# A change to a kernel

A Trainium2 kernel in Tile. Each change is traced through the code before it is run; then its result is given, and at the end why.

## The inputs

From the reference program:

~~~python
D_MODEL = 1024
BATCH = 1
SEQ = 1024
DEPTH = 1
CHUNK = 64
N_ATTN_HEADS = 8
HEAD_DIM = 64
ATTN_WIDTH = N_ATTN_HEADS * HEAD_DIM
CONV_GROUPS = 8
CONV_WIDTH_CH = 512
CONV_K = 3
Q_BLOCK = 128
FFN_HIDDEN = int(math.ceil(8 * D_MODEL / 3 / 256) * 256)
RMS_EPS = 1e-6
_COLS = [ATTN_WIDTH, ATTN_WIDTH, ATTN_WIDTH, N_ATTN_HEADS,
         CONV_WIDTH_CH, CONV_WIDTH_CH, CONV_WIDTH_CH,
         D_MODEL, D_MODEL]
IN_COLS = sum(_COLS)
_SPLITS = list(np.cumsum(_COLS)[:-1])
kernel_name = "hybrid_shortconv_fox_sandwich_block"
_drawn_inputs = setup_inputs
def setup_inputs(seed: int = 0) -> dict:
    key = jax.random.key(seed)
    ks = jax.random.split(key, 12)
    f32 = jnp.float32
    def nrm(k, shape, fan_in):
        return jax.random.normal(k, shape, f32) * (fan_in ** -0.5)
    def gain(k):
        return 1.0 + 0.05 * jax.random.normal(k, (DEPTH, D_MODEL), f32)
    return {
        "x": jax.random.normal(ks[0], (BATCH, SEQ, D_MODEL), f32),
        "norm_mix_pre": gain(ks[1]),
        "norm_mix_post": gain(ks[2]),
        "w_in": nrm(ks[3], (DEPTH, D_MODEL, IN_COLS), D_MODEL),
        "b_f": 2.0 + 0.5 * jax.random.normal(ks[4], (DEPTH, N_ATTN_HEADS), f32),
        "conv_w": nrm(ks[5], (DEPTH, CONV_K, CONV_WIDTH_CH), CONV_K),
        "w_branch": nrm(ks[6], (DEPTH, 2, ATTN_WIDTH, D_MODEL), ATTN_WIDTH),
        "w_out": nrm(ks[7], (DEPTH, D_MODEL, D_MODEL), D_MODEL),
        "norm_ffn_pre": gain(ks[8]),
        "norm_ffn_post": gain(ks[9]),
        "w_gate_up": nrm(ks[10], (DEPTH, D_MODEL, 2 * FFN_HIDDEN), D_MODEL),
        "w_down": nrm(ks[11], (DEPTH, FFN_HIDDEN, D_MODEL), FFN_HIDDEN),
    }
def setup_inputs(seed=0):
    import zlib
    import numpy as np
    out = dict(_drawn_inputs(seed))
    spreads = {}
    factors = {}
    for name, (base, spread) in spreads.items():
        noise = np.random.default_rng([zlib.crc32(name.encode()), seed]).standard_normal(out[name].shape)
        drawn = base * np.exp(spread * noise) if base else spread * noise
        out[name] = __import__('jax').numpy.asarray(drawn.astype(out[name].dtype))
    for name, factor in factors.items():
        out[name] = (out[name] * factor).astype(out[name].dtype)
    return out
~~~

## The kernel

This version passes the check below. Parts that the changes do not touch are left out, as marked.

~~~python
from collections import defaultdict, deque
from contextlib import ExitStack
from types import SimpleNamespace
import concourse.bass as bass
import concourse.tile as tile
from concourse import mybir
from concourse.masks import make_identity, make_upper_triangular
from concourse._compat import with_exitstack
F32 = mybir.dt.float32
F32R = mybir.dt.float32r
AF = mybir.ActivationFunctionType
ALU = mybir.AluOpType
PSUM = bass.MemoryType.PSUM
DRAM = bass.MemoryType.DRAM
P = 128
S = 1024
D = 1024
KT = D // P
ST = S // P
NC = 512
H = 8
# ... lines 22 to 32 left out
VF = AW + H
TAIL = 4
NPRE = 10
B11, B21, B22, T1, T2, T3, T4 = range(7)
@with_exitstack
def block_kernel(
# ... lines 39 to 44 left out
    b_f: bass.AP,
# ... lines 46 to 53 left out
):
    n1, n2 = slice(0, NC), slice(NC, S)
    engines = ("tensor", "vector", "scalar", "gpsimd", "sync")
    strict = [()]
    class InOrder:
        def __init__(self, name):
            self.name, self.engine = name, getattr(bass_nc, name)
        def __getattr__(self, name):
            def call(*args, **kw):
                ins = getattr(self.engine, name)(*args, **kw)
                if self.name in strict[0] and ins is not None:
# ... lines 65 to 77 left out
    def pool(name, bufs=1, side="left", space=None):
        kw = dict(name=name, bufs=bufs)
        if space is not DRAM:
            kw["reuse_waits"] = "tile"
        if space is not None:
# ... lines 83 to 88 left out
    def f32(ap):
        return ap.bitcast(F32)
    def add(o, a, b):
        nc.vector.tensor_tensor(o, a, b, op=ALU.add)
    def sub(o, a, b):
        nc.vector.tensor_tensor(o, a, b, op=ALU.subtract)
    def mul(o, a, b):
        nc.vector.tensor_tensor(o, a, b, op=ALU.mult)
    def copy(o, a):
        nc.scalar.activation(o, a, AF.Copy)
    def split(hi, lo, src):
        copy(hi, src)
        sub(lo, src, f32(hi))
# ... lines 102 to 107 left out
    cpool, _ = pool("const")
    stat, _ = pool("stat", 4, side="right")
    dpool, _ = pool("dram", space=DRAM)
# ... lines 111 to 125 left out
    bf = cpool.tile([P, H], F32, name="bf")
    ff = cpool.tile([P, ST, H], F32, name="ff")
    gcol = cpool.tile([P, KT], F32, name="gcol")
# ... lines 129 to 138 left out
    def bcast_row(row, p, **kw):
        g = p.tile([P, row.shape[-1]], F32, **kw)
        nc.sync.dma_start(g, row.partition_broadcast(P))
        return g
    def st_tile(name, w=1):
        return stat.tile([P, w], F32, tag=name, name=name)
    def rms_scale(ssq, rest=None, tile_=st_tile, w=1, between=None):
        va, sq, r0 = (tile_(n, w) for n in ("va", "sq", "r0"))
        eps = -0.5 * EPS if rest is None else rest[1]
        nc.vector.tensor_scalar(va, ssq, -0.5 / D, eps, op0=ALU.mult, op1=ALU.add)
        if rest is None:
            nc.scalar.activation(sq, va, AF.Sqrt, scale=-2.0)
        else:
            nc.scalar.activation(sq, ssq, AF.Sqrt, scale=1.0 / D, bias=rest[0])
        if between:
            between()
        nc.vector.reciprocal(r0, sq)
        t0, r1 = (tile_(n, w) for n in ("t0", "r1"))
        if w == 1:
            nc.vector.scalar_tensor_tensor(t0, r0, va, r0, op0=ALU.mult, op1=ALU.mult)
        else:
            mul(t0, r0, va)
            mul(t0, t0, r0)
        nc.vector.scalar_tensor_tensor(r1, t0, 1.5, r0, op0=ALU.add, op1=ALU.mult)
        return r1
    zp, z_close = pool("z", side="right")
    def z_tile(name, dt=F32, w=S):
        return zp.tile([P, S], dt, tag="z", name=name, bufs=2)[:, :w]
    h_pool, h_close = pool("h1", side="right")
    def h_pair(name, shape):
        return [h_pool.tile(shape, F32R, name=f"{name}{t}") for t in "hl"]
    hB11 = h_pair("hB11", [P, 4, NC])
    hT12 = h_pair("hT12", [P, 2, 4, NC])
    hB21 = h_pair("hB21", [P, 4, NC])
    hT34 = h_pair("hT34", [P, 2, 4, NC])
    hB22 = h_pair("hB22", [P, 4, NC])
    ax, ax_close = pool("ax", side="right")
    ap, ap_close = pool("a")
    av, av_close = pool("av")
    psa, psa_close = pool("psa", 4, space=PSUM)
    def load_x(st):
        xt = ax.tile([P, D], F32, tag="x", name="xt", bufs=3)
        rows = x2d[st * P : (st + 1) * P, :]
        for c in (n1, n2) if st == 0 else (slice(0, D),):
            nc.sync.dma_start(xt[:, c], rows[:, c])
        return xt
    wrs = []
    def b12_tile():
        return ap.tile([P, NC + P], F32, tag="b12", name="b12", bufs=2)
    def load_wv():
        k = len(wrs)
        if k < 4:
            wr = ax.tile([P, VF], F32, tag="wr", name="wr", bufs=4)
        else:
            wr = b12_tile()[:, :VF] if k < 6 else z_tile("wr", w=VF)
        nc.sync.dma_start(wr, win[k * P : (k + 1) * P, C_V : C_V + VF])
        wrs.append(wr)
    strict[0] = engines
    gm = ax.tile([P, D], F32, name="gm")
# ... lines 198 to 208 stand in the diff
    wvl = av.tile([P, KT, VF], F32R, name="wvl")
    def vs_tile():
        return av.tile([P, VF], F32, tag="vs", name="vs", bufs=2)
    for _ in range(2):
        vs_tile()
    spin = psa.tile([P, 2, NC], F32, tag="pv", name="spin", bufs=2)
    zero = ap.tile([P, 4, P], F32R, tag="b12h", name="zero", bufs=2)
    nc.vector.memset(f32(zero), 0.0)
    sub(mask, tri, ident)
    nc.vector.tensor_scalar(mask, mask, BIG, None, op0=ALU.mult)
    def spins(n):
        for _ in range(n):
            nc.tensor.matmul(
                spin[:, 0, :], zero[:, 0, :], zero.rearrange("p a b -> p (a b)"),
                start=True, stop=True,
            )
# ... lines 225 to 231 stand in the diff
        copy(wvh[:, k, :], wrs[k])
    def wv_low(k):
        sub(wvl[:, k, :], wrs[k], f32(wvh[:, k, :]))
    def norm_sum(st):
        xt = xq.popleft()
        hn = ap.tile([P, D], F32, tag="hn", name="hn", bufs=2)
        ssq = st_tile("ssq")
        nc.scalar.activation(hn, xt, AF.Square, accum_out=ssq)
        return xt, hn, ssq
    def norm_rest(st, xt, hn, rs):
        nc.vector.scalar_tensor_tensor(hn, xt, rs, gm, op0=ALU.mult, op1=ALU.mult)
        if st + 3 < ST:
            xq.append(load_x(st + 3))
        return hn
# ... lines 246 to 256 stand in the diff
            for k in range(4):
# ... lines 258 to 293 stand in the diff
        b12l = ap.tile([P, 4, P], F32R, tag="b12l", name="b12l", bufs=2)
        split(b12h, b12l, tps[0])
        bot = [t[:, :, ss] for t in hB22]
        split(*bot, tps[1])
        copy(b12, tps[0])
        def rest():
            t12, t34 = (
                z_tile(n).rearrange("p (t k s) -> p t k s", t=2, k=4) for n in ("t12", "t34")
            )
            sub(t12[:, 0], b12, hraw[:, 0:4, ss])
            sub(t12[:, 1], tps[1], t12[:, 0])
            sub(t34[:, 0], tps[1], b12)
            sub(t34[:, 1], hraw[:, 4:8, ss], t12[:, 1])
            split(*(t[:, :, :, ss] for t in hT12), t12)
# ... lines 308 to 331 stand in the diff
            src = ops[k // 4]
            for n in range(2):
                cs = slice(n * hv, (n + 1) * hv)
                mm3(
                    pv[:, n, :hv],
                    (src[0][:, k % 4, :], src[1][:, k % 4, :]),
                    (wvh[:, k, cs], wvl[:, k, cs]),
                    k == 0,
                    k == KT - 1,
                )
        v_out(st, pv)
    flast = []
    def v_out(st, pv):
        vs = vs_tile()
        copy(vs.rearrange("p (n c) -> p n c", n=2), pv[:, :, :hv])
        nc.gpsimd.dma_start(v_dram[st * P : (st + 1) * P, :], vs[:, :AW])
        flast.append((st, vs))
        if st:
            for t, x in flast:
                add(ff[:, t, :], x[:, AW:VF], bf)
            flast.clear()
    xt = xq.popleft()
    hn = ap.tile([P, D], F32, tag="hn", name="hn", bufs=2)
    s2, part = st_tile("s2", 2), [st_tile("nm") for _ in range(2)]
    for n, c in enumerate((n1, n2)):
        nc.scalar.activation(hn[:, c], xt[:, c], AF.Square, accum_out=s2[:, n : n + 1])
        if n == 0:
            for o, by in zip(part, (1.0, -0.5)):
                nc.vector.tensor_scalar(
# ... lines 361 to 399 stand in the diff
            hn = norm(st + 2)
        if st + 3 == ST:
            ax_close()
            w0, w0_close = pool("w0", side="right")
            def w0_tile(tag, dt=F32R):
                return w0.tile([P, KT, P], dt, tag=tag, name=tag, bufs=1)
            r0, h0, l0 = w0_tile("r0", F32), w0_tile("h0"), w0_tile("l0")
# ... lines 407 to 413 stand in the diff
    wpool, _ = pool("w")
    def flat(t):
        return t.rearrange("p a b -> p (a b)")
    def kblk(t):
        return t.rearrange("p (a b) -> p a b", b=P)
    def wtile(tag, bufs, dt=F32, shape=(P, KT, P)):
        return wpool.tile(list(shape), dt, tag=tag, name=tag, bufs=bufs)
    def raw_t():
        return wtile("raw", 3)
    def hi_t():
        return wtile("hi", 4, F32R)
    def lo_t():
        return wtile("lo", 3, F32R)
    def s4_t():
        return wtile("s4", 1, F32, (P, 4, P))
    def s4h_t():
        return wtile("s4h", 2, F32R, (P, 4, P))
    def s4l_t():
        return wtile("s4l", 2, F32R, (P, 4, P))
    def kmaj(src):
        return src.rearrange("(k p) m -> p k m", p=P)
    LO, UP = slice(0, 4), slice(4, 8)
    def prep_first(src1, there=None):
        if there is None:
            r1 = raw_t()
            nc.sync.dma_start(r1, kmaj(src1))
            h1, l1 = hi_t(), lo_t()
            split(h1, l1, r1)
        else:
            r1, h1, l1 = there
        return dict(A11=(h1[:, LO], l1[:, LO]), A12=(h1[:, UP], l1[:, UP])), r1
    def rest_steps(src2, r1):
        r2 = raw_t()
        nc.sync.dma_start(r2, kmaj(src2))
        yield
        a11, a12, a21, a22 = r1[:, LO], r1[:, UP], r2[:, LO], r2[:, UP]
        sx = wtile("sx", 1)
        s2, s3 = sx[:, LO], sx[:, UP]
        sub(s3, a11, a21)
        s1 = a21
        add(s1, a21, a22)
        sub(s2, s1, a11)
        s4 = s4_t()
        sub(s4, a12, s2)
        yield
        hx, lx = hi_t(), lo_t()
        split(hx, lx, sx)
        yield
        h2, l2 = hi_t(), lo_t()
        split(h2, l2, r2)
        yield
        h4, l4 = s4h_t(), s4l_t()
        split(h4, l4, s4)
# ... lines 467 to 471 left out
    def prep_rest(src2, r1):
# ... lines 473 to 477 left out
        sub(s3, a11, a21)
        s1 = a21
        add(s1, a21, a22)
        sub(s2, s1, a11)
        hx, lx = hi_t(), lo_t()
        split(hx, lx, sx)
        h2, l2 = hi_t(), lo_t()
        split(h2, l2, r2)
        s4 = s4_t()
        sub(s4, a12, s2)
        h4, l4 = s4h_t(), s4l_t()
        split(h4, l4, s4)
# ... lines 490 to 517 left out
    def strassen_first(w, hb, psp, tmp):
# ... lines 519 to 521 left out
        copy(p1, b1)
        prod(b1, w["A12"], hb[B21], False)
        return b1, p1
    def strassen(w, hb, psp, tmp, p1=None, steps=None):
        def add_(*args):
            if steps is None:
                return add(*args)
            strict[0] = ("vector",)
            add(*args)
            strict[0] = ()
            next(steps)
        b1 = None
        if p1 is None:
# ... lines 535 to 537 left out
            copy(p1, b1)
# ... lines 539 to 545 left out
        if b1 is not None:
# ... lines 547 to 555 left out
    def wo_steps(k):
# ... lines 557 to 564 left out
        strict[0] = ("vector",)
        nc.vector.tensor_copy(h[:, 0], b[:, 1])
        sub(a[:, 0], a[:, 1], a[:, 0])
        sub(a[:, 1], b[:, 1], a[:, 1])
        sub(h[:, 1], b[:, 1], f32(h[:, 0]))
        for t in range(2):
            nc.gpsimd.dma_start(w22_dram[t, k], f32(h[:, t]))
        sub(b[:, 1], b[:, 1], a[:, 0])
        sub(b[:, 0], b[:, 0], b[:, 1])
        strict[0] = ()
        for n, t in enumerate(both):
            yield
            h = flat(w0_tile("h0")).rearrange("p (a b) -> p a b", a=2)
            copy(h, t)
            strict[0] = ("vector",)
            sub(t.bitcast(F32R), t, f32(h))
            strict[0] = ()
# ... lines 582 to 584 left out
    class Pairs:
        def __init__(self, srcs, prep=None):
            self.srcs = deque(srcs)
            self.q = deque()
            self.prep = prep or prep_pair
# ... lines 590 to 595 left out
        def later(self):
# ... lines 597 to 600 left out
            for _ in range(4):
                next(g)
            strict[0] = ("vector",)
            self.q.append(next(g))
            strict[0] = ()
# ... lines 606 to 608 left out
    cs_ = t0_.tile([P, H, ST], F32, name="cs_")
    for _ in range(2):
        t0_.tile([P, 2 * ST], F32, tag="rsum", name="rsum", bufs=2)
# ... lines 612 to 624 left out
    pairs = Pairs([(wcols(a), wcols(b)) for _, _, a, b in jobs[2:]])
    def forget_sums():
        tmp = s4_t().rearrange("p a b -> p (a b)").rearrange("p (n s h) -> n p s h", n=8, s=ST)
# ... lines 628 to 631 left out
        nc.vector.scalar_tensor_tensor(na, ff, -1.0, ff, op0=ALU.mult, op1=ALU.min)
# ... lines 633 to 640 left out
        sub(d1, ea, d1)
        ru = ft("ru")
        nc.vector.reciprocal(ru, u1)
        mul(d1, d1, ru)
        add(ln, ln, d1)
        logf = ft("logf")
        nc.vector.scalar_tensor_tensor(logf, ff, 0.0, ln, op0=ALU.min, op1=ALU.subtract)
        pre = ft("pre")
        nc.gpsimd.memset(pre[:, 0, :], 0.0)
        for st in range(1, ST):
            add(pre[:, st, :], pre[:, st - 1, :], logf[:, st - 1, :])
        return logf, pre
    def forget_store(logf, pre):
        cps = bank(psm, "cps")[:, : ST * H].rearrange("p (s h) -> p s h", s=ST)
# ... lines 655 to 658 left out
        nc.tensor.transpose(ctp[: H * ST, :], cs_.rearrange("p h s -> p (h s)"), ident)
        cT = t_(pp, "so")[: H * ST, :P]
        nc.vector.tensor_copy(cT, ctp[: H * ST, :])
        nc.gpsimd.dma_start(c_dram.rearrange("h (s p) -> (h s) p", p=P), cT)
    def cb_of(j, e, again=False):
        key = j, e, again
        if key not in cbs:
            if j % 2 and not again:
                cbs[key] = t1.tile([P, S], F32, tag="cb", name="cb", bufs=2)
            else:
                cbs[key] = rows4[:, e]
            nc.sync.dma_start(cbs[key], c_dram[2 * j + e].partition_broadcast(P))
# ... lines 671 to 681 left out
    def split_q(j, c):
        qq, (qh, ql, _, _) = qks[j][0], stacks[j]
        nc.scalar.activation(qh[:, c], qq[:, c], AF.Copy, scale=-0.125)
        return lambda: nc.vector.scalar_tensor_tensor(
            ql[:, c], qq[:, c], -0.125, f32(qh[:, c]), op0=ALU.mult, op1=ALU.subtract
        )
    def split_k(j, c):
        _, _, kh, kl = stacks[j]
        copy(kh[:, c], f32(kl[:, c]))
        if c.stop == S:
            return lambda: sub(kl, f32(kl), f32(kh))
    def load_v(j):
        if j:
            t = t1.tile([P, ST, P], F32, tag="v", name="v", bufs=2)
        else:
            t = z_tile("v0").rearrange("p (s c) -> p s c", c=P)
# ... lines 698 to 701 left out
    def qk(j, i):
# ... lines 703 to 705 left out
        sps = [pss.tile([P, 2, NC], F32, tag="S", name="sp", bufs=2) for _ in range(1 + wide)]
        parts = [(0, n // 2), (n // 2, n)] if wide else [(0, n)]
        qi = slice(i * P, (i + 1) * P)
        for b, (k0, k1) in enumerate(parts):
            for x, (q_, k_) in enumerate(((qh, kh), (qh, kl), (ql, kh))):
                for e in range(2):
                    r = slice(e * HD, (e + 1) * HD)
# ... lines 713 to 730 left out
    def p_tile(t, e):
        if (t, e) not in ps_:
            if t == 1:
                ps_[t, e] = flat(wtile("sx", 1) if e else raw_t())
            else:
                ps_[t, e] = (
                    t1.tile([P, S], F32, tag="p", name="pt", bufs=2) if t % 2 else rows4[:, 2 + e]
# ... lines 738 to 760 left out
    def expo(t, i, e):
        c = e * ST + i
        pt = p_cols(t, i, e)
        nc.scalar.activation(
            pt, pt, AF.Exp, bias=nms.pop((t, i, e)), scale=-1.0,
            accum_out=rsums[steps[t][0]][:, c : c + 1],
        )
    def turn_bank(t, e, half, engine):
        n = sum(i + 1 for i in steps[t][1])
        ks = range(4 * half, min(4 * half + 4, n))
        if not ks:
            return
        if (t, e) not in ptTs:
            ptTs[t, e] = (
                t1.tile([P, ST, P], F32, tag="pT", name="ptT", bufs=4)
# ... lines 776 to 778 left out
        if (t, e, half) == (NU - 1, 1, 0):
            tps = kblk(pst.tile([P, NC], F32, tag="mb", name="tps"))
        else:
            tps = pss.tile([P, 4, P], F32, tag="T", name="tps", bufs=2)
        for k in ks:
            nc.tensor.transpose(
                tps[:, k - ks[0], :], ps_[t, e][:, k * P : (k + 1) * P], ident
            )
        o, a = ptTs[t, e][:, ks[0] : ks[-1] + 1, :], tps[:, : len(ks), :]
        def drain():
            if engine == "ACT":
                copy(o, a)
# ... lines 791 to 797 left out
    def step_qk(t):
        j, rows_ = steps[t]
        if j not in rsums:
            rsums[j] = t0_.tile([P, 2 * ST], F32, tag="rsum", name="rsum", bufs=2)
        for i in rows_:
            sps[t, i] = qk(j, i)
    def last_pair(w):
# ... lines 805 to 808 left out
        all_ = slice(0, S)
# ... lines 810 to 812 left out
        copy(c21, ma)
# ... lines 814 to 851 left out
    h1b = [hB11, hB21, hB22]
    for hh, hl in (hT12, hT34):
        h1b += [(hh[:, b], hl[:, b]) for b in range(2)]
    for ij, (kind, j, _, _) in enumerate(jobs):
# ... lines 856 to 859 left out
        if ij < 2:
            if ij == 0:
                strict[0] = ("vector", "scalar", "sync")
                heads = [
                    prep_first(wcols(a), t) for (_, _, a, _), t in zip(jobs, ((r0, h0, l0), None))
# ... lines 865 to 868 left out
                for n, (w, _) in enumerate(heads):
# ... lines 870 to 874 left out
                    copy(p1, b1)
# ... lines 876 to 884 left out
                strict[0] = ()
            (w, r1), (c11, p1, _) = heads[ij], firsts[ij]
# ... lines 887 to 889 left out
            _, c12, c21, c22 = strassen(w, h1b, psm, pp, p1)
# ... lines 891 to 901 left out
        else:
            w = pairs.get()
            psm_close()
            strict[0] = engines
            pss, pss_close = pool("pss", space=PSUM)
            c11, c12, c21, c22 = last_pair(w)
        if kind == "qk":
            so = c11
            if ij > 1:
                so = pp.tile([P, NC], F32, tag="so", name="so")
                copy(so, c11)
            for r, c, t in ((0, n1, so), (0, n2, c12), (1, n1, c21), (1, n2, c22)):
                nc.gpsimd.dma_start(qk_dram[j][r, :, c], t)
        elif kind == "z":
            zt = z_tile("zt")
            mul(zt[:, n1], c21, c11)
            mul(zt[:, n2], c12, c22)
            zts[j] = zt
        elif kind == "gb":
            for m, parts in ((j, (c11, c12)), (j + 1, (c21, c22))):
                zt = zts.pop(m)
                for n in range(2):
                    o = n * NC
                    ot = pp.tile([P, NC], F32, tag="so", name="ot")
                    nc.vector.tensor_scalar(
                        ot, zt[:, o : o + NC], cw[:, 2, m : m + 1], None, op0=ALU.mult
                    )
                    for t in (1, 0):
                        lag = 2 - t
                        c = slice(0 if n else lag, NC)
                        nc.vector.scalar_tensor_tensor(
                            ot[:, c], zt[:, o + c.start - lag : o + NC - lag],
                            cw[:, t, m : m + 1], ot[:, c], op0=ALU.mult, op1=ALU.add,
                        )
                    mul(ot, ot, parts[n])
                    nc.gpsimd.dma_start(ya_dram[m][:, o : o + NC], ot)
        else:
            so = c11
            strict[0] = ()
# ... lines 941 to 945 left out
            for r, c, t in ((0, n1, so), (0, n2, c12), (1, n1, c21), (1, n2, c22)):
# ... lines 947 to 951 left out
    um = um_pool.tile([P, KT, S], F32, name="um")
# ... lines 953 to 956 left out
    def halves_of(n, name="y"):
        return [
            yq.tile([P, 4, NC], F32R, tag=f"y{t}{n}", name=f"{name}{t}{n}", bufs=1) for t in "hl"
# ... lines 960 to 963 left out
    t1, t1_close = pool("att1")
    for _ in range(2):
        t1.tile([P, S], F32, tag="p", name="pt", bufs=2)
    strict[0] = engines
    yas = {}
    def load_ya(n, m):
# ... lines 970 to 972 left out
        for x in range(2):
            nc.sync.dma_start(yr[:, x], ya_dram[m + x][:, (n1, n2)[n]])
            yas[n, m + x] = yr[:, x]
    def halve(hi, lo, src):
        copy(hi, src)
        return lambda: sub(lo, src, f32(hi))
# ... lines 979 to 987 left out
    def load_sg(d):
        for n, ns in enumerate((n1, n2)):
# ... lines 990 to 995 left out
    def branch_a(d, n, psp, tag):
        ns = (n1, n2)[n]
# ... lines 998 to 1002 left out
        for k in range(4):
# ... lines 1004 to 1007 left out
            yield None if k < 3 else lambda: mul(um[:, d, ns], sgs[d, n], ps)
# ... lines 1009 to 1016 left out
    def inverse(j, part=None):
        n = ST if part is None else ST // 2
        o = (part or 0) * n
        invs[j] = st_tile("ri", 2 * ST)[:, : 2 * n].rearrange("p (e i) -> p e i", e=2)
# ... lines 1021 to 1023 left out
    def inverse_rows(j, psp, tag, bufs=1, part=None):
        n = ST if part is None else ST // 2
        o = slice((part or 0) * n * P, ((part or 0) + 1) * n * P)
        tr = psp.tile([P, 4, P], F32, tag=tag, name="tr", bufs=bufs)[: 2 * n, 0, :]
        nc.tensor.transpose(tr, invs[j].rearrange("p e i -> p (e i)"), ident)
        def drain():
            rT = t1.tile([2 * ST, P], F32, tag="rT", name="rT", bufs=2)[: 2 * n]
# ... lines 1031 to 1036 left out
            for e in range(2):
                nc.sync.dma_start(
                    rb[e * HD : (e + 1) * HD, :], ri_dram[j][e, o].partition_broadcast(HD)
                )
            if part is None:
                rbs[j, 0], rbs[j, 1] = rb[:, n1], rb[:, n2]
            else:
                rbs[j, part] = rb
        return drain
    po = [None]
    def pv_pair(t):
        j, rows_ = steps[t]
        k0 = 0
        for i in rows_:
# ... lines 1051 to 1062 left out
            if i % 4 == 0:
                copy(
# ... lines 1065 to 1067 left out
    def divide(j, n):
        ns = (n1, n2)[n]
        mul(yb[:, j, ns], yb[:, j, ns], rbs[j, n])
# ... lines 1071 to 1090 left out
    cuts, at = defaultdict(list), defaultdict(list)
    for j, parts in (
        (1, ((2, "k", n1), (3, "k", n2), (4, "q", n2), (7, "q", n1))),
        (2, ((9, "k", n1), (10, "k", n2), (10, "q", n2), (13, "q", n1))),
        (3, ((14, "k", n1), (15, "q", n1), (16, "k", n2), (17, "q", n2))),
    ):
        cuts[parts[0][0]].append(do(qk_tiles, j))
        for t, what, c in parts:
            cuts[t].append(do(split_q if what == "q" else split_k, j, c))
# ... lines 1100 to 1107 left out
    at[2].append(do(q_load, 1))
    for t, j in ((7, 2), (13, 3)):
        at[t] += [do(load_kv, j), do(q_load, j)]
    for t, n, m in ((2, 0, 0), (3, 0, 2), (3, 1, 0), (7, 1, 2)):
        at[t].append(do(load_ya, n, m))
    for d, t in enumerate((2, 6, 8, 11, 13, 17, 20, 23)):
        at[t].append(do(load_wa, d))
    for d, t in enumerate((3, 6, 10, 11, 15, 17, 21, 24)):
        at[t].append(do(load_sg, d))
    at[18] += [do(cb_of, 3, 0, True), do(cb_of, 3, 1, True)]
    for k in range(4):
        at[19].append(do(load_wb, k))
    rows = {9: (0, None), 14: (1, None), 20: (2, None), 22: (3, 0)}
    for t, (j, part) in rows.items():
        at[t - 1].append(do(inverse, j, part))
        for n in range(2) if part is None else ():
            at[t + 2 + n * (j < 2)].append(do(divide, j, n))
    at[NU].append(do(divide, 3, 0))
    load_kv(1)
    for t in range(2, NU + 2):
        turned = None
# ... lines 1129 to 1133 left out
        if t == NU:
            early = [m for m in (next(fill) for _ in range(units.pop(t))) if m]
        if 6 < t <= NU:
            pv_pair(t - 2)
        if t in rows:
            turned = inverse_rows(rows[t][0], pst, "mb", part=rows[t][1])
# ... lines 1140 to 1149 left out
        if turned:
            turned()
# ... lines 1152 to 1160 left out
        muls = [m for m in (next(fill, None) for _ in range(units.get(t, 0))) if m]
# ... lines 1162 to 1181 left out
        for f in lows + muls + at.pop(t, []):
            f()
    assert not at and not cuts and next(fill, None) is None, (at, cuts)
# ... lines 1185 to 1190 left out
    def yb_split(n, ks):
        ns = (n1, n2)[n]
        for k in ks:
            split(yb2[n][0][:, k, :], yb2[n][1][:, k, :], yb[:, k, ns])
    for m in branch_a(KT - 1, 0, psm, "mm"):
        pass
    for n in range(2):
        nc.scalar.activation(sgs[KT - 1, n], sgs[KT - 1, n], AF.Sigmoid)
    m()
    yb2 = [halves_of(0)]
    for m in branch_a(KT - 2, 1, psm, "mm"):
# ... lines 1202 to 1204 left out
    for m in branch_a(KT - 1, 1, psm, "mm"):
# ... lines 1206 to 1211 left out
    strict[0] = ()
    yb_close()
    wo_pool, wo_close = pool("wo", side="right")
    def wide_op(p, name, n=1):
        shape = [P, 4, NC] if n == 1 else [P, n, 4, NC]
        return [p.tile(shape, F32R, tag=f"{name}{t}", name=f"{name}{t}", bufs=1) for t in "hl"]
# ... lines 1218 to 1233 left out
    def um_of(p):
        s0, s1 = (slice((2 * p + t) * P, (2 * p + t + 1) * P) for t in range(2))
        return um[:, :, s0], um[:, :, s1]
    def halves(hi, lo, src):
        copy(hi, src)
        return lambda: sub(lo, src, f32(hi))
# ... lines 1240 to 1245 left out
    def um_sums(p):
        a1, a2 = um_of(p)
        sx = wtile("sx", 1)
        sub(sx[:, UP], a1[:, LO], a2[:, LO])
        add(a2[:, LO], a2[:, LO], a2[:, UP])
        sub(sx[:, LO], a2[:, LO], a1[:, LO])
# ... lines 1252 to 1261 left out
    def um_4(p, sx):
        s4 = s4_t()
        sub(s4, um_of(p)[0][:, UP], sx[:, LO])
        h4, l4 = s4h_t(), s4l_t()
        return dict(S4=(h4, l4)), halves(h4, l4, s4)
    def from_raw():
        return tuple(raw_t().bitcast(F32R) for _ in range(2))
    ops0 = {}
    def um_ops0():
        w, low = um_first(0, from_raw)
        low()
        ops0.update(w)
        sx = um_sums(0)
        w, low = um_x(sx, lambda: (raw_t().bitcast(F32R), lo_t()))
# ... lines 1276 to 1280 left out
        return low, low2, low4
    for n in range(2):
        ns = slice(n * NC, (n + 1) * NC)
        for d in range(KT):
            ds_ = slice(d * P, (d + 1) * P)
            sg = sg_tile()
            nc.sync.dma_start(sg, sg_dram[d][1, :, ns])
            if d == KT - 1:
                strict[0] = ("scalar",)
                nc.scalar.activation(sg, sg, AF.Sigmoid)
                strict[0] = ()
# ... lines 1292 to 1298 left out
            mul(sg, sg, ps)
            add(um[:, d, ns], um[:, d, ns], sg)
            if n == 0 and d < 4:
                op, half = (w11, w21)[d // 2], slice(d % 2 * 2, d % 2 * 2 + 2)
                split(
                    op[0][:, half], op[1][:, half],
                    load_wo(d * 2, n1),
# ... lines 1306 to 1322 left out
    nc.sync.dma_start(gcol, norm_ffn_pre[0].rearrange("(k p) -> p k", p=P))
    strict[0] = engines
    nc.scalar.activation(warm, ones[:, 0:1], AF.Sqrt)
    for low in lows:
        low()
    class Rows:
        def __init__(self, p):
            self.p = p
            self.s2 = es_tile("s2", 4)
            self.c, self.hn = {}, {}
# ... lines 1333 to 1338 left out
        def scale(self, between=None):
            ssq = es_tile("ssq")
            add(ssq, self.s2[:, 0:2], self.s2[:, 2:4])
            self.rs = rms_scale(ssq, None, es_tile, 2, between)
        def load_g(self):
            self.gpo = flat(raw_t() if self.p < 3 else wtile("sx", 1))
            nc.sync.dma_start(self.gpo, norm_mix_post[0].partition_broadcast(P))
# ... lines 1346 to 1348 left out
        def load_x(self, tiles):
            self.x = tiles
            for t, x in enumerate(tiles):
                nc.sync.dma_start(x, kblk(x2d[self.rows(t), :]))
        def rows(self, t):
            return slice((2 * self.p + t) * P, (2 * self.p + t + 1) * P)
        def residual(self, *ts):
            if 0 in ts:
                self.x2 = [z_tile("x2") for _ in range(2)]
            for t in ts:
                for n, ns in enumerate((n1, n2)):
                    nc.vector.scalar_tensor_tensor(
                        self.x2[t][:, ns], self.c[t, n], self.rs[:, t : t + 1],
                        self.gpo[:, ns], op0=ALU.mult, op1=ALU.mult,
                    )
                    if self.x[t] is None:
# ... lines 1365 to 1367 left out
                if self.x[t] is not None:
                    add(kblk(self.x2[t]), kblk(self.x2[t]), self.x[t])
        def squares(self, *ts):
            if not self.hn:
                self.ssq = es_tile("ssq")
            for t in ts:
                nc.gpsimd.dma_start(x2_dram[self.rows(t), :], self.x2[t])
                self.hn[t] = flat(raw_t())
                nc.scalar.activation(
                    self.hn[t], self.x2[t], AF.Square, accum_out=self.ssq[:, t : t + 1]
                )
        def normed(self, between=None):
            rs = self.rs = rms_scale(self.ssq, None, es_tile, 2, between)
            return lambda: [
                nc.scalar.activation(self.hn[t], self.x2[t], AF.Copy, scale=rs[:, t : t + 1])
                for t in range(2)
            ]
        def turn(self):
            both = slice(2 * self.p * P, (2 * self.p + 2) * P)
            for q in range(4):
                tp = psm.tile([P, 2, 2 * P], F32, tag="mm", name="tp")
                for k in range(2):
                    for t in range(2):
                        nc.tensor.transpose(
                            tp[:, k, t * P : (t + 1) * P],
                            self.hn[t][:, (2 * q + k) * P : (2 * q + k + 1) * P], ident,
                        )
                for k in range(2):
                    kt = 2 * q + k
                    nc.scalar.activation(
                        um[:, kt, both], tp[:, k, :], AF.Copy, scale=gcol[:, kt : kt + 1]
                    )
# ... lines 1400 to 1402 left out
    def f_load(f):
        if f in (5, 6):
            fw[f] = [(s4h_t if f == 5 else s4l_t)() for _ in range(2)]
# ... lines 1406 to 1412 left out
    def f_halves(f):
        r = fw[f]
        h, l = hi_t(), lo_t()
        if f in (5, 6):
            lows = [halves(h[:, c], l[:, c], f32(x)) for c, x in zip((LO, UP), r)]
            low = lambda: [x() for x in lows]
        else:
            low = halves(h, l, r)
        fw[f] = dict(A11=(h[:, LO], l[:, LO]), A12=(h[:, UP], l[:, UP]))
        return low
    def f_a(f):
# ... lines 1424 to 1426 left out
        copy(p1, b1)
        nc.gpsimd.dma_start(pre_dram[f][0], p1)
        fw[f]["b1"] = b1
    def f_b(f):
# ... lines 1431 to 1433 left out
        copy(c11, w["b1"])
# ... lines 1435 to 1438 left out
    def hb_split(n):
        op = wide_op(wo_pool, ("w11", "w21")[n])
        hb.append(op)
        lows = [
            halves(*(t[:, k : k + 2] for t in op), um[:, 4 * n + k : 4 * n + k + 2, n1])
            for k in (0, 2)
        ]
        def low():
            for x in lows:
                x()
        return low
    w = ops0
    prev = None
    for p in range(4):
# ... lines 1453 to 1457 left out
        copy(p1, b1)
# ... lines 1459 to 1485 left out
        if not more:
            here.load_x([
                wo_pool.tile([P, 2 * KT, 2 * P], F32, tag=f"w12{t}", name="xt", bufs=1)[:, :KT, :P]
                for t in "hl"
# ... lines 1490 to 1521 left out
        here.scale()
        if prev:
            prev.turn()
# ... lines 1525 to 1530 left out
    def h2_sums(sl):
        a = slice(sl * P, (sl + 1) * P)
        b = slice(NC + sl * P, NC + (sl + 1) * P)
# ... lines 1534 to 1536 left out
        sub(u[:, 0], b12, b11)
        sub(u[:, 1], b22, u[:, 0])
# ... lines 1539 to 1544 left out
        for x in ((b22, b12), (b21, u[:, 1])):
            ws.append(t_(fp, "c22").rearrange("p (k s) -> p k s", k=4))
            sub(ws[-1], *x)
        yield
        late = [halves(*(t[:, :, a] for t in op), w) for op, w in zip((h3, h4), ws)]
        for low in lows:
            low()
        yield
        for low in late:
            low()
# ... lines 1555 to 1584 left out
    prev.turn()
# ... lines 1586 to 1626 left out
    strict[0] = ()
# ... lines 1628 to 1632 left out
    def y_sums(k):
        y1, y2 = y_slot(2 * k), y_slot(2 * k + 1)
        u = um[:, 4 * (k % 2) + 2 : 4 * (k % 2) + 4, :].rearrange("p a (b c) -> p (a b) c", b=2)
        ops = dict(A11=y1[:, n1], A12=y2[:, n1], A22=y2[:, n2])
        ops |= {f"S{n + 1}": u[:, n] for n in range(4)}
        add(ops["S1"], y1[:, n2], ops["A22"])
        sub(ops["S3"], ops["A11"], y1[:, n2])
        sub(ops["S2"], ops["S1"], ops["A11"])
        sub(ops["S4"], ops["A12"], ops["S2"])
        for o, t in ops.items():
            nc.gpsimd.dma_start(a_dram[o][k // 2][k % 2], t)
    rest = Pairs([f_src(f) for f in range(NPRE)], prep_rest_alone)
    whole = Pairs([f_src(f) for f in range(NPRE, NF)])
    for f in range(NF):
        if f < NPRE:
            g1 = z_tile("c11")
            p1 = t_(fp, "c21") if f else g1[:, n2]
            g1 = g1[:, n1]
            nc.gpsimd.dma_start(p1, pre_dram[f][0])
            nc.gpsimd.dma_start(g1, pre_dram[f][1])
            strict[0] = ("vector",) if f == 1 else ()
            w = rest.get(1 + (f > 0))
            strict[0] = ("vector",) if f == 0 else ()
            _, g2, u1_, u2 = strassen(w, hb, psm, fp, p1, None if f else rest.later())
            strict[0] = ()
# ... lines 1658 to 1663 left out
        for g, u, ns in ((g1, u1_, n1), (g2, u2, n2)):
            sg = sgs[:, ns]
            strict[0] = ("scalar",) if f == 0 else ()
            nc.scalar.activation(sg, g, AF.Silu)
            strict[0] = ()
            mul(yf[:, ns], sg, u)
        if f % 2:
            y_sums(f // 2)
        if f == NF - 2:
            ra, rb = pairs_of(raw_t()), pairs_of(raw_t())
            nc.sync.dma_start(ra, a_dram["A11"][0].rearrange("k p c -> p k c"))
            nc.sync.dma_start(rb, wd[0][:, 0:2, n1])
            down0 = [(pairs_of(hi_t()), pairs_of(lo_t())) for _ in range(2)]
            split(*down0[0], ra)
            split(*down0[1], rb)
# ... lines 1679 to 1683 left out
    for _ in range(4):
# ... lines 1685 to 1689 left out
    count = {"raw": 0, "ops": 1}
# ... lines 1691 to 1693 left out
    def g_tile(tag, bufs, dt=F32):
        return gp.tile([P, 2, NC], dt, tag=tag, name=tag, bufs=bufs)
    def d_raw():
        count["raw"] += 1
        n = count["raw"]
        return pairs_of(raw_t()) if n < 3 or n % 2 else g_tile("graw", 4)
    def d_ops():
        n = count["ops"] % SETS
        count["ops"] += 1
# ... lines 1703 to 1711 left out
    def load_w(h, cols, g, t=None):
        t = cut(d_raw() if t is None else t, g)
        nc.sync.dma_start(t, wd[h][:, 2 * g : min(2 * g + 2, NK), cols])
        return t
    def moving(o, g):
        k, l = cut(tk[g], g), cut(tl[g], g)
        if o == "B11":
            load_w(0, n1, g, k)
            return k, None
        if o == "B21":
            w = load_w(1, n1, g)
            def then():
                if g == 0:
                    load_w(0, n1, g, k)
                sub(k, load_w(0, n2, g), k)
            return w, then
        if o == "T1":
            def then():
                load_w(1, n2, g, l)
                sub(k, l, k)
            return k, then
        if o == "B22":
            def then():
                load_w(0, n1, g, l)
                sub(l, k, l)
            return l, then
        if o == "T2":
            return k, lambda: sub(k, load_w(1, n1, g), k)
        return l if o == "T3" else k, None
    def prep_down(a, b, g):
# ... lines 1742 to 1747 left out
        ha, hb_ = (tuple(cut(t, g) for t in x) for x in (ha, hb_))
        split(*ha, ra)
        split(*hb_, rb)
        if then is not None:
# ... lines 1752 to 1763 left out
    def banks():
        return [bank(psm, "pd") for _ in range(4)]
    def down(acc, ops, k, sl, start, stop, first):
        (ah, al), (bh, bl) = ops
        ss = slice(sl * P, (sl + 1) * P)
        kw = {} if first else dict(skip_group_check=True)
        mm3(
            acc[sl], (ah[:, k, ss], al[:, k, ss]), (bh[:, k, :], bl[:, k, :]),
            start, stop, **kw,
        )
    def product(acc, first, done, tail=1, between=None):
        for g in range(NG - tail):
            ops = get_down()
            for k in range(min(2, NK - 2 * g)):
                for sl in range(4):
                    at = 2 * g + k
                    down(acc, ops, k, sl, first and at == 0, at == NK - 1, first)
            if between and g < 4:
                between(g)
        if between:
            for g in range(NG - tail, 4):
                between(g)
        late = [(g, get_down()) for g in range(NG - tail, NG)]
        for sl in range(4):
            for g, ops in late:
                for k in range(min(2, NK - 2 * g)):
                    down(acc, ops, k, sl, False, 2 * g + k == NK - 1, first)
            done(sl)
    def quarter(slot):
        return [um[:, slot + sl // 2, (sl % 2) * NC : (sl % 2 + 1) * NC] for sl in range(4)]
# ... lines 1794 to 1796 left out
    sums = {n: wide(f"sum_{n}") for n in ("c11", "c12", "c22", "c21", "both", "rest", "half")}
    pad(gp, 72, "pad_g")
    def sq_scale(o, c, key, sl):
        junk = gp.tile([P, NC], F32, tag="junk", name="junk", bufs=2)
        nc.scalar.activation(junk, c, AF.Square, accum_out=sums[key][:, sl : sl + 1])
        mul(o, c, gfo[:, n1 if key in ("c11", "c21") else n2])
# ... lines 1803 to 1806 left out
    def finish(tile_, xt, rs, parts):
        for ns, c in parts:
            nc.vector.scalar_tensor_tensor(c, c, rs, xt[:, ns], op0=ALU.mult, op1=ALU.add)
            nc.sync.dma_start(o2d[tile_ * P : (tile_ + 1) * P, ns], c)
    rs0, xts0 = [], []
    def rows_0(sl):
        if sl == 0:
# ... lines 1814 to 1817 left out
            rs0.append(rms_scale(sums["both"], None, wide, 4))
        finish(sl, xts0[sl], rs0[0][:, sl : sl + 1], ((n1, c11[sl]), (n2, c12[sl])))
# ... lines 1820 to 1841 left out
    product(
        zb, False, to(c12, copy, zb),
        between=lambda sl: sq_scale(c11[sl], c11[sl], "c11", sl),
    )
    product(xb, False, to(c12, add, c12, xb))
    product(xb, False, to(c22, add, c22, xb), between=rows_0)
# ... lines 1848 to 1882 left out
~~~

## The check

Each version is built for the chip and then run in the instruction-level simulator with its race detector on. The run must end, and the outputs must be finite and agree with the reference within bounds. A version can fail by a data race, a semaphore race, a deadlock, NaN or inf, wrong values, a read of memory that it has not written, or a refusal by the build. The simulator fills memory that was never written with NaN and refuses most reads of bytes that still belong to an earlier tile. Tile gives a tile its slot at its first write; tiles of one tag take their slots in the order in which the code first writes them, while other ready work may be reordered; a deadlock over slots is found when the kernel is built. The race detector takes semaphore waits and drains, with what follows from them, as order. Queue order serves between TensorE's matmuls and transposes, except in the row-tile case below; on another engine it does not order a compute instruction's write after an earlier compute instruction's read, whatever the distance. It also counts as data races, when nothing orders them, two engines on one PSUM bank and 32-partition quadrant, reads included; two matmuls from different row tiles of one tiling mode into one bank and quadrant; and two Pool instructions in which different Q7 cores both read or both write the same 16 partitions, the cores being counted from each operand's start partition. A wait on an engine's compute instruction covers its earlier compute instructions. Most reads of SBUF or PSUM bytes last written under another tensor's name are refused, padding included.

## Change 1, to the kernel above

~~~diff
--- before.py
+++ after.py
@@ -198,11 +198,11 @@
     g8 = gm[:KT, :P]
     xq = deque([load_x(0)])
     nc.sync.dma_start(g8, norm_mix_pre[0].rearrange("(k p) -> k p", p=P))
-    for _ in range(2):
+    xq.append(load_x(1))
+    for k in range(8):
         load_wv()
-    xq.append(load_x(1))
-    for _ in range(6):
-        load_wv()
+        if k == 4:
+            xq.append(load_x(2))
     warm = st_tile("warm")
     nc.scalar.activation(warm, ones[:, 0:1], AF.Sqrt)
     wvh = av.tile([P, KT, VF], F32R, name="wvh")
@@ -225,7 +225,6 @@
     spins(7)
     gps = psa.tile([P, 4, P], F32, tag="mm", name="gps")[:, 0, :KT]
     nc.tensor.transpose(gps, g8, ident[:KT, :KT])
-    xq.append(load_x(2))
     nc.sync.dma_start(gm, norm_mix_pre[0].partition_broadcast(P))
     spins(4)
     def wv_high(k):
@@ -246,11 +245,7 @@
     def norm(st):
         xt, hn, ssq = norm_sum(st)
         return norm_rest(st, xt, hn, rms_scale(ssq))
-    hraw = None
-    def turn(st, hn):
-        nonlocal hraw
-        sl = st % 4
-        ss = slice(sl * P, (sl + 1) * P)
+    def turned(hn):
         tps = []
         for q in range(2):
             tp = psa.tile([P, 4, P], F32, tag="mm", name="tp")
@@ -258,36 +253,35 @@
                 kt = 4 * q + k
                 nc.tensor.transpose(tp[:, k, :], hn[:, kt * P : (kt + 1) * P], ident)
             tps.append(tp)
+        return tps
+    hraw = av.tile([P, KT, NC], F32, name="hraw")
+    class Scaled:
+        def __init__(self, st):
+            self.ss = slice(st * P, (st + 1) * P)
+            self.ops = [tuple(t[:, :, self.ss] for t in b) for b in (hB11, hB21)]
+        def raw(self, q):
+            return hraw[:, 4 * q : 4 * q + 4, self.ss]
+        def turn(self, hn):
+            self.tps = turned(hn)
+        def scale(self, q):
+            g = gcol[:, 4 * q : 4 * q + 4].unsqueeze(2).broadcast_to([P, 4, P])
+            mul(self.raw(q), self.tps[q], g)
+        def high(self, q):
+            copy(self.ops[q][0], self.raw(q))
+        def low(self, q):
+            sub(self.ops[q][1], self.raw(q), f32(self.ops[q][0]))
+    def turn(st, hn):
+        ss = slice(st % 4 * P, (st % 4 + 1) * P)
+        tps = turned(hn)
         if st < 4:
-            if hraw is None:
-                hraw = av.tile([P, KT, NC], F32, name="hraw")
             ops = []
             for q, hb_ in enumerate((hB11, hB21)):
                 hh, hl = (t[:, :, ss] for t in hb_)
-                if st > 1:
-                    split(hh, hl, tps[q])
-                else:
-                    g = [gcol[:, k : k + 1] for k in range(4 * q, 4 * q + 4)]
-                    for k in range(4):
-                        nc.scalar.activation(hh[:, k, :], tps[q][:, k, :], AF.Identity, scale=g[k])
-                    if st == 0:
-                        wv_low(q)
-                    for k in range(4):
-                        nc.vector.scalar_tensor_tensor(
-                            hl[:, k, :], tps[q][:, k, :], g[k], f32(hh[:, k, :]),
-                            op0=ALU.mult, op1=ALU.subtract,
-                        )
+                split(hh, hl, tps[q])
                 ops.append((hh, hl))
             def rest():
                 for q in range(2):
-                    if st > 1:
-                        copy(hraw[:, 4 * q : 4 * q + 4, ss], tps[q])
-                    else:
-                        for k in range(4 * q, 4 * q + 4):
-                            nc.scalar.activation(
-                                hraw[:, k, ss], tps[q][:, k % 4, :], AF.Identity,
-                                scale=gcol[:, k : k + 1],
-                            )
+                    copy(hraw[:, 4 * q : 4 * q + 4, ss], tps[q])
             return ops, rest
         b12 = b12_tile()[:, :NC].rearrange("p (a b) -> p a b", b=P)
         b12h = ap.tile([P, 4, P], F32R, tag="b12h", name="b12h", bufs=2)
@@ -308,24 +302,20 @@
             split(*(t[:, :, :, ss] for t in hT34), t34)
         return [(b12h, b12l), bot], rest
     hv = VF // 2
-    def v_parts(ops, at):
-        pv = psa.tile([P, 2, NC], F32, tag="pv", name="pv", bufs=2)
-        def part(k, a, w):
-            for n in range(2):
-                nc.tensor.matmul(
-                    pv[:, n, :hv], ops[k // 4][a][:, k % 4, :],
-                    w[:, k, n * hv : (n + 1) * hv],
-                    start=k == 0 and w is wvh and a == 0, stop=k == KT - 1 and w is wvl,
-                )
-        for k in range(KT):
-            part(k, 0, wvh)
-            part(k, 1, wvh)
-            if k:
-                part(k - 1, 0, wvl)
-            if k in at:
-                at[k]()
-        part(KT - 1, 0, wvl)
-        return pv
+    class Parts:
+        def __init__(self, ops):
+            self.ops, self.seen = ops, 0
+            self.pv = psa.tile([P, 2, NC], F32, tag="pv", name="pv", bufs=2)
+        def run(self, what, *ks):
+            a, w = {"hh": (0, wvh), "lh": (1, wvh), "hl": (0, wvl)}[what]
+            for k in ks:
+                self.seen += 1
+                for n in range(2):
+                    nc.tensor.matmul(
+                        self.pv[:, n, :hv], self.ops[k // 4][a][:, k % 4, :],
+                        w[:, k, n * hv : (n + 1) * hv],
+                        start=self.seen == 1, stop=self.seen == 3 * KT,
+                    )
     def v_tile(st, ops):
         pv = psa.tile([P, 2, NC], F32, tag="pv", name="pv", bufs=2)
         for k in range(KT):
@@ -361,39 +351,98 @@
                     o, s2[:, 0:1], by / D, by * EPS, op0=ALU.mult, op1=ALU.add
                 )
     rs0 = rms_scale(s2[:, 1:2], part)
-    nc.vector.tensor_copy(gcol, gps)
-    wv_high(0)
     nc.vector.tensor_scalar(hn[:, n1], xt[:, n1], rs0, None, op0=ALU.mult)
     nc.scalar.activation(hn[:, n2], xt[:, n2], AF.Identity, scale=rs0)
+    nc.vector.tensor_copy(gcol, gps)
     xq.append(load_x(3))
+    t0, t1 = Scaled(0), Scaled(1)
+    t0.turn(hn)
+    spins(4)
+    xt1, hn1, ssq1 = norm_sum(1)
+    wv_high(0)
+    t0.scale(0)
+    t0.high(0)
+    def between():
+        t0.scale(1)
+        t0.low(0)
+    rs1 = rms_scale(ssq1, between=between)
+    v0, v1 = Parts(t0.ops), Parts(t1.ops)
+    v0.run("hh", 0)
+    v0.run("lh", 0)
     wv_high(1)
-    cur = turn(0, hn)
-    xt1, hn1, ssq1 = norm_sum(1)
-    for k in (2, 3):
-        wv_high(k)
-    rs1 = rms_scale(ssq1, between=lambda: wv_low(2))
+    v0.run("hh", 1)
+    v0.run("lh", 1)
+    t0.high(1)
+    nc.vector.tensor_scalar(hn1[:, n1], xt1[:, n1], rs1, None, op0=ALU.mult)
+    nc.scalar.activation(hn1[:, n2], xt1[:, n2], AF.Identity, scale=rs1)
+    xq.append(load_x(4))
+    t1.turn(hn1)
+    wv_low(0)
+    wv_high(2)
+    v0.run("hh", 2)
+    v0.run("lh", 2)
+    v0.run("hl", 0)
+    wv_high(3)
+    t0.low(1)
+    v0.run("hh", 3)
+    v0.run("lh", 3)
     wv_high(4)
-    nc.scalar.activation(hn1, xt1, AF.Identity, scale=rs1)
-    xq.append(load_x(4))
-    for k in range(5, KT):
-        wv_high(k)
-    for k in range(3, KT):
-        wv_low(k)
-    for st in range(ST):
+    t1.scale(0)
+    t1.high(0)
+    wv_low(1)
+    v0.run("hh", 4)
+    v0.run("lh", 4)
+    v0.run("hl", 1)
+    wv_high(5)
+    t1.low(0)
+    t1.scale(1)
+    v1.run("hh", *range(4))
+    v1.run("lh", *range(4))
+    wv_high(6)
+    wv_low(2)
+    t1.high(1)
+    v1.run("hl", 0, 1)
+    t1.low(1)
+    wv_high(7)
+    wv_low(3)
+    for k in (2,):
+        v0.run("hl", k)
+        v1.run("hl", k)
+    v0.run("hh", 5)
+    v0.run("lh", 5)
+    xt2, hn, ssq2 = norm_sum(2)
+    v0.run("hl", 3)
+    v1.run("hl", 3)
+    wv_low(4)
+    v0.run("hh", 6)
+    v0.run("lh", 6)
+    rs2 = rms_scale(ssq2, between=lambda: wv_low(5))
+    v1.run("hh", 4)
+    v1.run("lh", 4)
+    v1.run("hh", 5)
+    v1.run("lh", 5)
+    norm_rest(2, xt2, hn, rs2)
+    v0.run("hl", 4)
+    v1.run("hl", 4)
+    wv_low(6)
+    v0.run("hh", 7)
+    v0.run("lh", 7)
+    wv_low(7)
+    v0.run("hl", 5, 6, 7)
+    sum3 = norm_sum(3)
+    v_out(0, v0.pv)
+    nc.gpsimd.dma_start(bf, b_f[0].partition_broadcast(P))
+    v1.run("hh", 6, 7)
+    v1.run("lh", 6, 7)
+    cur = turn(2, hn)
+    v1.run("hl", 5, 6, 7)
+    strict[0] = ("vector", "scalar", "gpsimd")
+    hn = norm_rest(3, *sum3[:2], rms_scale(sum3[2]))
+    cur[1]()
+    v_out(1, v1.pv)
+    strict[0] = ()
+    for st in range(2, ST):
         ops, rest = cur
-        if st == 0:
-            def second():
-                nonlocal cur
-                cur = turn(1, hn1)
-            pv0 = v_parts(ops, {4: second})
-            strict[0] = ("vector", "scalar", "gpsimd")
-            sum2 = norm_sum(2)
-            rest()
-            hn = norm_rest(2, *sum2[:2], rms_scale(sum2[2]))
-            v_out(0, pv0)
-            nc.gpsimd.dma_start(bf, b_f[0].partition_broadcast(P))
-            strict[0] = ()
-            continue
         if st + 1 < ST:
             cur = turn(st + 1, hn)
         if st + 2 < ST:
@@ -407,7 +456,8 @@
             nc.sync.dma_start(r0, win[:, C_Q : C_Q + P].rearrange("(k p) m -> p k m", p=P))
             split(h0, l0, r0)
         v_tile(st, ops)
-        rest()
+        if st > 2:
+            rest()
     av_close()
     ap_close()
     psa_close()
~~~

### Trace

1. The hunks, in order.
 - Loads: `load_x(1)` moves ahead of the eight `load_wv()` calls, and `load_x(2)` goes out after k == 4. This touches tags x (3), wr (4), b12 (2), z (2).
 - The later `load_x(2)`, before the broadcast into `gm`, is removed.
 - `turned(hn)` is factored out. `hraw` [P, 8, 512] is made early. The new class `Scaled` handles rows 0 and 1: `mul` from PSUM into `hraw`, then high and low into hB11/hB21. `turn` loses its st < 2 branches.
 - `v_parts` becomes `Parts`, an accumulator over two banks of tag pv.
 - The prologue for tiles 0 to 3 is written out by hand, and the loop starts at 2.
 - `rest()` is called only for st > 2.

2. Does `xq` still pair rows with tiles? The loads append 0, 1, 2. `xt = xq.popleft()` takes 0, then 3 is appended. `norm_sum(1)` takes 1, and 4 is appended. `norm_sum(2)` takes 2, and `norm_rest(2, ...)` appends 5. `norm_sum(3)` takes 3, and `norm_rest(3, ...)` appends 6. In the loop at st=2, `norm(4)` takes 4 and appends 7. st=5 takes 7, the last. The pairing holds.

3. Can a slot of tag x (3) wait on something later in the code? `load_x(3)` needs x0, whose last readers are the two `hn` scalings just above it. `load_x(4)` needs x1, last read by the `hn1` scalings just above. `load_x(5)` needs x2, read by the `scalar_tensor_tensor` before the append. Each release precedes its load in code order, and the same-engine edges of `strict` also follow code order. No cycle forms.

4. `wrs`: k=0..3 take the wr slots, 4 and 5 take b12, 6 and 7 take z. The last readers are `wv_low(4)` to `wv_low(7)`, all before the loop. The next writers of b12 and z are in `turn(4)`, called at st=3, and its rest. They come later. `gm` holds `g8` in its first 8 rows until the transpose into `gps`. The broadcast into `gm` still follows that transpose in code, so the tracked write-after-read holds. Its first reader is `norm_rest(2)`.

5. PSUM space: mm has 4 one-bank tiles and pv has 2 tiles of two banks, 8 banks in all. The mm order is gps, t0's pair, t1's pair, turn(2), turn(3), turn(4).
 - The fifth mm tile (t1's second) needs a slot. `nc.vector.tensor_copy(gcol, gps)`, above `t0.turn(hn)`, frees one.
 - turn(2) needs t0's pair, freed by `t0.scale(0)` and `t0.scale(1)`, both earlier.
 - turn(3), at st=2, needs t1's pair, freed by `t1.scale(0)` and `t1.scale(1)`.
 - turn(4), at st=3, needs turn(2)'s pair. Its last readers are in `cur[1]()`, which is called explicitly before the loop.
 - turn(5), at st=4, needs turn(3)'s pair, released by `rest()` at the end of st=3.
 The ring never waits forward.

6. Tag pv: `spin`, v0.pv, v1.pv, then `v_tile(2)`. v1.pv is first written at `v1.run("hh", *range(4))`. By then `spin` has had its last access, the `spins(4)` after `t0.turn(hn)`. `v_tile(2)` needs v0.pv, read by `v_out(0, v0.pv)`. `v_tile(3)` needs v1.pv, read by `v_out(1, v1.pv)`. Both reads precede the loop.

7. Are the accumulation flags right? `start=self.seen == 1` is true for both n at the first k, one bank each. `stop` needs `seen == 24`.
 - v0: hh 0,1,2,3,4,5,6,7 is 8. lh the same is 8. hl 0; 1; 2; 3; 4; 5,6,7 is 8. Total 24.
 - v1: hh 0-3; 4; 5; 6,7 is 8. lh is 8. hl 0,1; 2; 3; 4; 5,6,7 is 8. Total 24.
 The two groups stay open together, but in separate banks. The Trainium skill's PSUM page says that a first matmul clears bits only over the 2 KiB bank holding its output, so neither clears the other's. The transposes go to mm banks.

8. Is any matmul operand read before its first write?
 - v0 hh/lh 0: `t0.high(0)`, then `t0.low(0)` inside `between`, and `wv_high(0)` are all earlier.
 - v0 hh/lh 1, 2, 3: `wv_high(1)`, (2), (3) each stand just before.
 - v0 hl 0 follows `wv_low(0)`.
 - v0 hh/lh 4 uses `ops[1]`: `t0.high(1)` and `t0.low(1)` are earlier, with `wv_high(4)`. hl 1 follows `wv_low(1)`.
 - v1 hh/lh 0-3: `t1.scale(0)`, `t1.high(0)`, `t1.low(0)` are earlier.
 - v1 hl 0,1 need wvl 0 and 1, both present. hl 2 follows `wv_low(2)`, and hl 3 follows `wv_low(3)`.
 - v0 5: `wv_high(5)` is earlier. v0 6 and 7: `wv_high(6)` and `wv_high(7)` are earlier.
 - v1 4, 5: `t1.high(1)` and `t1.low(1)` are earlier.
 - hl 4 follows `wv_low(4)`. hl 5,6,7 of v0 come after `wv_low(5)` (run in rs2's `between`), `wv_low(6)` and `wv_low(7)`.
 All closed.

9. `Scaled` operands. `mul(self.raw(q), self.tps[q], g)` is a VectorE op with output SBUF [P,4,128] fp32, one PSUM input and one SBUF input. The PSUM page allows at most one tensor input from PSUM, so this is legal. `g` is `gcol[:, 4q:4q+4]` with a step of 0 over 128, so column k scales block 4q+k, as the old per-k scale did. `gcol` is written before `t0.scale(0)`. `unsqueeze` and `broadcast_to` appear in no other printed line, so their existence rests on the library. `high` writes F32R through `copy`. `low` writes F32R from two SBUF inputs, both starting at partition 0, so the quadrant hazard does not arise.

10. Is `hraw` whole when `turn(4..7)` reads it? Columns 0-255 come from four `scale` calls. Columns 256-383 come from `cur[1]()` of turn(2). Columns 384-511 come from `rest()` at st=3, since 3 > 2. `turn(4)` itself only splits `tps`. Its rest, which reads `hraw[:, 0:4, ss]` with ss = 0-127, runs at the end of st=4. The skipped `rest()` at st=2 is the one already run.

11. The hn ring (2): hn0 is read by `t0.turn`. hn1 is read by `t1.turn`. hn2 takes hn0's slot at `norm_sum(2)`. hn3 takes hn1's at `norm_sum(3)`, after `t1.turn(hn1)`. `turn(2, hn)` runs while `hn` still names hn2, because the rebinding to row 3 comes after. hn4, at st=2, takes hn2's slot after turn(2). The stat tags have 4 slots, and each `rms_scale` result is used before four more are made.

12. v_out: vs has two slots. `v_out(1)` adds t=0 and t=1 with `bf`, whose DMA is issued before it. `v_out(2)` reuses vs0 after that add. The moved bf load still has its reader after it.

13. Names: `t1` is rebound by `pool("att1")` and `turned` by `turned = None`. Every call of `Scaled`, `between` and `turn` lies before those lines. `hraw` needs no `nonlocal` now. Its size is unchanged, so no pool grows.

14. Weighing: the counts, rings and first writes all close. The riskiest new access is the VectorE `mul` that reads `tps` in PSUM and fills `hraw` for rows 0 and 1. It closes with `nc.vector.tensor_copy(gcol, gps)` and `t0.turn(hn)` ahead of it, and with Tile's tracked dependences on both inputs. What remains is the unprinted broadcast helper. The forecast is that the version passes.

Verdict before the run: it passes the check (chance of passing: 88 in 100).

### Result

The version passed the check.

## Why change 1 passed

A near version read memory that it had not written, or went out of bounds:

~~~text
RuntimeError: Attempt to read data for sbuf tensor bf_142 (id: 7) accessed memory that's uninitialized
~~~

From that version to this one:

~~~diff
--- before.py
+++ after.py
@@ -432,4 +432,5 @@
     sum3 = norm_sum(3)
     v_out(0, v0.pv)
+    nc.gpsimd.dma_start(bf, b_f[0].partition_broadcast(P))
     v1.run("hh", 6, 7)
     v1.run("lh", 6, 7)
@@ -438,7 +439,6 @@
     strict[0] = ("vector", "scalar", "gpsimd")
     hn = norm_rest(3, *sum3[:2], rms_scale(sum3[2]))
+    cur[1]()
     v_out(1, v1.pv)
-    cur[1]()
-    nc.gpsimd.dma_start(bf, b_f[0].partition_broadcast(P))
     strict[0] = ()
     for st in range(2, ST):
~~~

The easiest place to break was the first read of `bf`. The old prologue issued `nc.gpsimd.dma_start(bf, b_f[0].partition_broadcast(P))` after `v_out(0, pv0)`, and tile 1 went out later through the loop. The change writes both outputs by hand, so the load must now stand before `v_out(1, v1.pv)`.

In `v_out`, st = 0 appends to `flast` and skips the adds. At st = 1, `if st:` is true and `add(ff[:, t, :], x[:, AW:VF], bf)` runs for t = 0 and 1. Here the load stands right after `v_out(0, v0.pv)`, so both adds follow a write of `bf` in code, and Tile makes them wait for it.

The near version had the load after `v_out(1, v1.pv)`. Its adds then preceded every write of `bf`, with no earlier write to wait for. The message names tensor `bf_142` as read while uninitialized, which matches. The rule comes from the check: a version can fail by a read of memory that it has not written, as the adds' read of `bf` does. The pair also moves `cur[1]()` ahead of `v_out(1, v1.pv)`. That call touches `hraw` and the transposed banks, not `bf`, so the message does not concern it.

The rest holds by counts: each `Parts` group reaches `seen` = 24, and `rest()` for tile 2 runs once, as `cur[1]()`.

On a chip. No chip run of this version is shown, and a pass in the simulator leaves that open.

The trace in hindsight. The forecast was right. Step 12 decided the `bf` risk: it found the adds in `v_out(1)` and the DMA before them, though step 14 ranked the PSUM `mul` as riskiest instead. Step 10 is false in "`turn(4)` itself only splits `tps`": its body also runs `copy(b12, tps[0])` before `rest` is defined. Neither reads `hraw`, so the conclusion stands. The recounts hold: 8 + 8 + 8 = 24 for v0 and for v1, 4 + 2 × 2 = 8 banks, and the mm, pv, x and hn rings. Step 8 does not list v1's hl 5, 6, 7, whose low parts `wv_low(5)` to `wv_low(7)` come earlier. Step 9 left `unsqueeze(2).broadcast_to` to the library; the pass settles that it builds and gives acceptable values.

To carry over. When a loop's first trips are unrolled by hand, find for each constant loaded in between the first call that really reads it, deferred reads such as the `flast` list included, and check that its load stands earlier in the code.
